# RMSNorm statistics reworked: per-token sums of squares as PSUM columns, reciprocal root on a [128, 2] tile, spread back through TensorE into PSUM

A Trainium2 kernel in raw Bass, reviewed for correctness before it was run.

## The reference

~~~python
import jax, jax.numpy as jnp
from jax import lax
import numpy as np
D_MODEL = 2048
BATCH = 1
SEQ = 256
DEPTH = 2
MIX_WIDTH = D_MODEL
EPS = 1e-6
LRU_WIDTH = MIX_WIDTH // 2
LRU_BLOCKS = 8
LRU_BLOCK_W = LRU_WIDTH // LRU_BLOCKS
CONV_W = 4
LRU_C = 8.0
MLSTM_WIDTH = MIX_WIDTH // 2
MLSTM_HEADS = 4
MLSTM_DV = MLSTM_WIDTH // MLSTM_HEADS
MLSTM_DK = MLSTM_DV // 2
MLSTM_QK = MLSTM_HEADS * MLSTM_DK
MLSTM_CHUNK = 128
AB_IN = 2 * LRU_WIDTH + 2 * MLSTM_QK + 2 * MLSTM_WIDTH + 2 * MLSTM_HEADS
SB_HEADS = 16
SB_HEAD_DIM = MIX_WIDTH // SB_HEADS
SB_BLOCK = 128
FFN_HIDDEN = ((8 * D_MODEL // 3 + 255) // 256) * 256
kernel_name = "hybrid_rglru_mlstm_stickbreaking_adaln"
def rmsnorm(x, g):
    xf = x.astype(jnp.float32)
    y = xf * lax.rsqrt(jnp.mean(xf * xf, axis=-1, keepdims=True) + EPS)
    return (y * g.astype(jnp.float32)).astype(x.dtype)
def causal_depthwise_conv(x, w, b):
    C = x.shape[-1]
    y = lax.conv_general_dilated(x, w[:, None, :], window_strides=(1,), padding=[(CONV_W - 1, 0)],
                                 dimension_numbers=("NWC", "WIO", "NWC"), feature_group_count=C)
    return y + b
def _linear_recurrence_combine(e1, e2):
    a1, b1 = e1
    a2, b2 = e2
    return a1 * a2, a2 * b1 + b2
def rglru(x, gate_w, gate_b, lam):
    B, S, _ = x.shape
    xb = x.reshape(B, S, LRU_BLOCKS, LRU_BLOCK_W)
    g = jnp.einsum("bsnd,gnde->gbsne", xb, gate_w).reshape(2, B, S, LRU_WIDTH) + gate_b[:, None, None, :]
    r = jax.nn.sigmoid(g[0])
    i = jax.nn.sigmoid(g[1])
    log_a = LRU_C * r * jax.nn.log_sigmoid(lam)
    a = jnp.exp(log_a)
    u = jnp.sqrt(-jnp.expm1(2.0 * log_a)) * (i * x)
    _, h = lax.associative_scan(_linear_recurrence_combine, (a, u), axis=1)
    return h
def mlstm_chunkwise(q, k, v, ig, fg):
    B, S, H, _ = q.shape
    L = MLSTM_CHUNK
    NC = S // L
    def chunks(t):
        t = t.reshape((B, NC, L, H) + t.shape[3:])
        return jnp.moveaxis(jnp.moveaxis(t, 1, 0), 3, 2)
    qc = chunks(q)
    kc = chunks(k * (MLSTM_DK ** -0.5))
    vc = chunks(v)
    lic = chunks(ig)
    lfc = chunks(jax.nn.log_sigmoid(fg))
    causal = jnp.tril(jnp.ones((L, L), dtype=bool))
    def step(carry, xs):
        C, n, m = carry
        qb, kb, vb, li, lf = xs
        bcum = jnp.cumsum(lf, axis=-1)
        Dm = jnp.where(causal, bcum[..., :, None] - bcum[..., None, :] + li[..., None, :], -jnp.inf)
        m_inter = bcum + m[..., None]
        m_t = jnp.maximum(m_inter, jnp.max(Dm, axis=-1))
        w_intra = jnp.exp(Dm - m_t[..., None])
        w_inter = jnp.exp(m_inter - m_t)
        s = jnp.einsum("bhtd,bhsd->bhts", qb, kb) * w_intra
        num = jnp.einsum("bhts,bhsv->bhtv", s, vb) + w_inter[..., None] * jnp.einsum("bhvd,bhtd->bhtv", C, qb)
        den = jnp.sum(s, axis=-1) + w_inter * jnp.einsum("bhd,bhtd->bht", n, qb)
        h = num / jnp.maximum(jnp.abs(den), jnp.exp(-m_t))[..., None]
        b_last = bcum[..., -1]
        gk = b_last[..., None] - bcum + li
        m_new = jnp.maximum(b_last + m, jnp.max(gk, axis=-1))
        decay = jnp.exp(b_last + m - m_new)
        wk = jnp.exp(gk - m_new[..., None])
        C_new = decay[..., None, None] * C + jnp.einsum("bhs,bhsv,bhsd->bhvd", wk, vb, kb)
        n_new = decay[..., None] * n + jnp.einsum("bhs,bhsd->bhd", wk, kb)
        return (C_new, n_new, m_new), h
    init = (jnp.zeros((B, H, MLSTM_DV, MLSTM_DK), jnp.float32),
            jnp.zeros((B, H, MLSTM_DK), jnp.float32),
            jnp.zeros((B, H), jnp.float32))
    _, hs = lax.scan(step, init, (qc, kc, vc, lic, lfc))
    return jnp.transpose(hs, (1, 0, 3, 2, 4)).reshape(B, S, H, MLSTM_DV)
def rglru_mlstm_mixer(h, w_in, w_out, conv_w, conv_b, gate_w, gate_b, lam, m_gate_b, m_norm_g):
    B, S, _ = h.shape
    f32 = jnp.float32
    proj = (h @ w_in).astype(f32)
    cuts = np.cumsum([LRU_WIDTH, LRU_WIDTH, MLSTM_QK, MLSTM_QK, MLSTM_WIDTH, MLSTM_WIDTH, MLSTM_HEADS])
    xa, ya, q, k, v, o, ig, fg = jnp.split(proj, cuts, axis=-1)
    xa = causal_depthwise_conv(xa, conv_w.astype(f32), conv_b.astype(f32))
    out_a = rglru(xa, gate_w.astype(f32), gate_b.astype(f32), lam.astype(f32)) * jax.nn.gelu(ya)
    mgb = m_gate_b.astype(f32)
    hb = mlstm_chunkwise(q.reshape(B, S, MLSTM_HEADS, MLSTM_DK), k.reshape(B, S, MLSTM_HEADS, MLSTM_DK),
                         v.reshape(B, S, MLSTM_HEADS, MLSTM_DV), ig + mgb[0], fg + mgb[1])
    hb = hb * lax.rsqrt(jnp.mean(hb * hb, axis=-1, keepdims=True) + EPS)
    hb = hb * m_norm_g.astype(f32).reshape(MLSTM_HEADS, MLSTM_DV)
    out_b = hb.reshape(B, S, MLSTM_WIDTH) * jax.nn.sigmoid(o)
    mix = jnp.concatenate([out_a, out_b], axis=-1).astype(h.dtype)
    return mix @ w_out
def _stick_breaking_block(qb, kp, vp, start):
    z = jnp.einsum("bhtd,bhsd->bhts", qb, kp) * (SB_HEAD_DIM ** -0.5)
    t_idx = start + jnp.arange(qb.shape[2])
    s_idx = jnp.arange(kp.shape[2])
    mask = s_idx[None, :] < t_idx[:, None]
    log_omb = jnp.where(mask, -jax.nn.softplus(z), 0.0)
    rev = lax.cumsum(log_omb, axis=3, reverse=True)
    log_A = jax.nn.log_sigmoid(z) + (rev - log_omb)
    A = jnp.where(mask, jnp.exp(log_A), 0.0)
    return jnp.einsum("bhts,bhsd->bhtd", A, vp)
def stick_breaking_mixer(h, w_qkv, w_out):
    B, S, _ = h.shape
    qkv = (h @ w_qkv).astype(jnp.float32).reshape(B, S, 3, SB_HEADS, SB_HEAD_DIM)
    qkv = jnp.transpose(qkv, (2, 0, 3, 1, 4))
    q, k, v = qkv[0], qkv[1], qkv[2]
    outs = []
    for start in range(0, S, SB_BLOCK):
        end = start + SB_BLOCK
        outs.append(_stick_breaking_block(q[:, :, start:end], k[:, :, :end], v[:, :, :end], start))
    o = jnp.concatenate(outs, axis=2)
    o = jnp.transpose(o, (0, 2, 1, 3)).reshape(B, S, SB_HEADS * SB_HEAD_DIM).astype(h.dtype)
    return o @ w_out
def swiglu(h, w1, w3, w2):
    return (jax.nn.silu(h @ w1) * (h @ w3)) @ w2
def setup_inputs(seed: int = 0) -> dict:
    key = jax.random.key(seed)
    ks = jax.random.split(key, 24)
    f32 = jnp.float32
    ne, no = (DEPTH + 1) // 2, DEPTH // 2
    def nrm(k, shape, scale):
        return jax.random.normal(k, shape, f32) * scale
    u = jax.random.uniform(ks[13], (ne, LRU_WIDTH), f32, 0.9, 0.999)
    mlstm_gate_b = jnp.stack([nrm(ks[14], (ne, MLSTM_HEADS), 0.1),
                              jax.random.uniform(ks[15], (ne, MLSTM_HEADS), f32, 3.0, 6.0)], axis=1)
    return {
        "x": nrm(ks[0], (BATCH, SEQ, D_MODEL), 1.0),
        "c": nrm(ks[1], (BATCH, D_MODEL), 1.0),
        "ada_w": nrm(ks[2], (DEPTH, 2, D_MODEL, 3 * D_MODEL), 0.5 * D_MODEL ** -0.5),
        "ada_b": nrm(ks[3], (DEPTH, 2, 3 * D_MODEL), 0.02),
        "norm_g": 1.0 + nrm(ks[4], (DEPTH, 2, D_MODEL), 0.02),
        "final_g": 1.0 + nrm(ks[5], (D_MODEL,), 0.02),
        "ffn_w1": nrm(ks[6], (DEPTH, D_MODEL, FFN_HIDDEN), D_MODEL ** -0.5),
        "ffn_w3": nrm(ks[7], (DEPTH, D_MODEL, FFN_HIDDEN), D_MODEL ** -0.5),
        "ffn_w2": nrm(ks[8], (DEPTH, FFN_HIDDEN, D_MODEL), FFN_HIDDEN ** -0.5),
        "ab_w_in": nrm(ks[9], (ne, D_MODEL, AB_IN), D_MODEL ** -0.5),
        "ab_w_out": nrm(ks[10], (ne, MIX_WIDTH, D_MODEL), MIX_WIDTH ** -0.5),
        "lru_conv_w": nrm(ks[11], (ne, CONV_W, LRU_WIDTH), CONV_W ** -0.5),
        "lru_conv_b": nrm(ks[12], (ne, LRU_WIDTH), 0.02),
        "lru_gate_w": nrm(ks[16], (ne, 2, LRU_BLOCKS, LRU_BLOCK_W, LRU_BLOCK_W), LRU_BLOCK_W ** -0.5),
        "lru_gate_b": nrm(ks[17], (ne, 2, LRU_WIDTH), 0.02),
        "lru_lambda": jnp.log(u) - jnp.log1p(-u),
        "mlstm_gate_b": mlstm_gate_b,
        "mlstm_norm_g": 1.0 + nrm(ks[18], (ne, MLSTM_WIDTH), 0.02),
        "sb_w_qkv": nrm(ks[19], (no, D_MODEL, 3 * SB_HEADS * SB_HEAD_DIM), D_MODEL ** -0.5),
        "sb_w_out": nrm(ks[20], (no, SB_HEADS * SB_HEAD_DIM, D_MODEL), (SB_HEADS * SB_HEAD_DIM) ** -0.5),
    }
def reference(x, c, ada_w, ada_b, norm_g, final_g, ffn_w1, ffn_w3, ffn_w2,
              ab_w_in, ab_w_out, lru_conv_w, lru_conv_b, lru_gate_w, lru_gate_b, lru_lambda,
              mlstm_gate_b, mlstm_norm_g, sb_w_qkv, sb_w_out):
    c_act = jax.nn.silu(c)
    for layer in range(DEPTH):
        j = layer // 2
        shift, scale, gate = jnp.split(c_act @ ada_w[layer, 0] + ada_b[layer, 0], 3, axis=-1)
        hn = rmsnorm(x, norm_g[layer, 0]) * (1.0 + scale[:, None, :]) + shift[:, None, :]
        if layer % 2 == 0:
            y = rglru_mlstm_mixer(hn, ab_w_in[j], ab_w_out[j], lru_conv_w[j], lru_conv_b[j],
                                  lru_gate_w[j], lru_gate_b[j], lru_lambda[j],
                                  mlstm_gate_b[j], mlstm_norm_g[j])
        else:
            y = stick_breaking_mixer(hn, sb_w_qkv[j], sb_w_out[j])
        x = x + gate[:, None, :] * y
        shift, scale, gate = jnp.split(c_act @ ada_w[layer, 1] + ada_b[layer, 1], 3, axis=-1)
        hn = rmsnorm(x, norm_g[layer, 1]) * (1.0 + scale[:, None, :]) + shift[:, None, :]
        x = x + gate[:, None, :] * swiglu(hn, ffn_w1[layer], ffn_w3[layer], ffn_w2[layer])
    return rmsnorm(x, final_g)
_drawn_inputs = setup_inputs
def setup_inputs(seed=0):
    import zlib
    import numpy as np
    out = dict(_drawn_inputs(seed))
    spreads = {}
    factors = {'norm_g': 4.498,
     'final_g': 7.544,
     'lru_conv_b': 8.0,
     'lru_gate_b': 8.0,
     'mlstm_norm_g': 27.36}
    for name, (base, spread) in spreads.items():
        noise = np.random.default_rng([zlib.crc32(name.encode()), seed]).standard_normal(out[name].shape)
        drawn = base * np.exp(spread * noise) if base else spread * noise
        out[name] = __import__('jax').numpy.asarray(drawn.astype(out[name].dtype))
    for name, factor in factors.items():
        out[name] = (out[name] * factor).astype(out[name].dtype)
    return out
~~~

## The kernel before

This version passed the check below.

Parts that the change does not touch are left out, as marked.

~~~python
from contextlib import ExitStack
import concourse.bass as bass
from concourse import mybir
ALU = mybir.AluOpType
ACT = mybir.ActivationFunctionType
AX = mybir.AxisListType
F32 = mybir.dt.float32
F32R = mybir.dt.float32r
P = 128
T = 256
D = 2048
KT = D // P
FFN = 5632
FT = FFN // P
EPS = 1e-6
HM = 4
DK = 128
DV = 256
DH = 128
LT = 8
LRU_C = 8.0
GROUPS = [16, 16, 12]
CH = 4
HALF = D // 2
HK = KT // 2
NEVER = -1e30
CREDIT = 4
EARLY = 2 * KT
UP = [2 * n // CH for n in GROUPS]
DOWN = KT // CH
FFN_BODIES = sum(UP) + DOWN * len(GROUPS)
# ... lines 32 to 37 left out
BODIES = FFN1 + FFN_BODIES
LAST_UPDATE = [None, OUT0, FFN0 + FFN_BODIES - DOWN, OUT1, BODIES - DOWN]
UPDATES = {"out0": 0, "down0": KT, "out1": KT * 4, "down1": KT * 5}
STORED = {"qk": (0, 4, 0, 4, 1.0), "o": (8, 4, 8, 4, 1.0), "x_branch": (16, 4, 16, 4, 1.0),
          "y_branch": (24, 4, 24, 4, 1.0), "q": (0, 0, 32, 8, float(DH) ** -0.5), "k": (4, 0, 36, 8, 1.0)}
TOKENS = ("v", "vs")
def run_stream(eng, body, between):
# ... lines 45 to 99 left out
    body(IN1, "q", 0, 0, 72, 2, True)
    with eng.Fori(0, 3) as g:
        b = g * 3 + (IN1 + 1)
        body(b, "k", 0, g, g * 3 + 73, 2)
# ... lines 104 to 118 left out
def split_lead(n, s):
    return n + (s + 2) // CH, (s + 2) % CH
def bass_trunk(nc, xT, c_row, wts, ada, ada_b, norm_g, wgate, conv, lru_w, lru_b, lam, gate_b, mnorm_g, out):
    with ExitStack() as ctx:
        def sb(name, shape, dt=F32):
            return ctx.enter_context(nc.sbuf_tensor(name, shape, dt))
        def sem(name):
            return ctx.enter_context(nc.semaphore(name))
        ps = ctx.enter_context(nc.psum_tensor("ps", [P, 8, 512], F32))
        x = sb("x", [P, KT, T])
        hn = sb("hn", [P, KT, 2, T], F32R)
        mid = sb("mid", [P, KT, 2, T], F32R)
        raw = sb("raw", [P, CH, D])
        whigh = sb("whigh", [P, 4, HALF], F32R)
        wlow = sb("wlow", [P, 4, HALF], F32R)
        adaw = sb("adaw", [P, 2, D])
        cact = sb("cact", [P, D])
        work = sb("work", [P, 34, T])
        mod = sb("mod", [P, 12 * KT])
        dots = sb("dots", [P, 4])
        gains = sb("gains", [P, 5, KT])
        slope = sb("slope", [P, KT])
        std = sb("std", [P, T])
        ones = sb("ones", [P, P])
        minus = sb("minus", [P, P])
        ident = sb("ident", [P, P])
        tri = sb("tri", [P, P])
        shut = sb("shut", [P, 2, P])
        pick = sb("pick", [P, HM, HM])
        epsb = sb("epsb", [P, 1])
        convw = sb("convw", [P, LT, 5])
        lrub = sb("lrub", [P, 2, LT])
        lamb = sb("lamb", [P, LT])
        lamt = sb("lamt", [P, 4, LT])
        lruc = sb("lruc", [P, 2, LT])
        mng = sb("mng", [P, 8])
        gb = sb("gb", [HM, 2])
        gcol = sb("gcol", [P, 2, HM])
        weight_loaded = [sem(f"weight_loaded{s}") for s in range(CH)]
        ada_loaded = [sem(f"ada_loaded{s}") for s in range(2)]
        names = """c_loaded norm_consts_loaded x_loaded small_loaded lru_w_loaded stored
            high_ready low_ready halves_multiplied chunks_evicted half_added half_stored
            unit_done mod_added c_ready consts_ready pick_ready
            square_step variance_ready std_ready rstd_ready slope_ready scaled_ready
            hn_high_ready hn_ready final_ready
            silu_ready hidden_product hidden_high hidden_ready
            gate_w_high gate_w_ready lam_abs lam_exp lam_ready
            gates_summed gate_halves gate_rows forget_abs forget_exp forget_log
            decay_rows gate_cols gate_cols_read m_scores_raw m_weights m_scored m_products m_floor_ready m_den_abs m_normed
            m_squared m_square_summed m_meansq m_roots m_rstd_rows m_rstd_spread o_ready m_gated m_out m_high
            conv_scaled conv_tap conv_ready lru_gates_ready lru_tanh lru_decay lru_a_ready lru_in_gated lru_root_in
            lru_roots lru_in lru_state gelu_ready lru_out lru_high mixer_low
                        s_scores s_abs s_exp1 s_log s_softplus s_masked s_logits s_probs
            s_out s_high s_low dve_chain pool_chain""".split()
        S = {n: sem(n) for n in names}
        QK, XC, X, Y = (work[:, i:i + 8, :] for i in (0, 8, 16, 24))
        GW = QK
        def flat(ap):
            return ap.rearrange("p a t -> p (a t)")
        def work_tile(i):
            return flat(work[:, bass.ds(i, 1), :])
        vtok = [flat(work[:, 16 + 4 * j:20 + 4 * j, :]) for j in range(2)]
        m_weight = flat(work[:, 24:27, :])[:, 0:T + P]
        m_score = flat(work[:, 24:27, :])[:, T + P:2 * (T + P)]
        m_floor = work[:, 27, :]
        m_square = work[:, 28:30, :]
        def m_square_sum(h):
            return std[:, :] if h == 2 else work[:, 30 + h, :]
        s_vtok = flat(work[:, 12:16, :]).rearrange("p (j n) -> p j n", j=2)
        def s_soft(w):
            return flat(work[:, 16 + 3 * w:19 + 3 * w, :]).rearrange("p (h n) -> p h n", h=2)
        def s_tmp(w):
            return flat(work[:, 22 + 3 * w:25 + 3 * w, :]).rearrange("p (h n) -> p h n", h=2)
        def row(i):
            return work[0:HM, 9 + i if i < 6 else 26 + i, :]
        gate_sum = work[0:2 * HM, 8, :]
        squares_sum = work[:, 31, :]
        square = work[:, 32, :]
        wg = mid[:, KT - 1, 0, :].rearrange("p (k h g) -> p k h g", k=KT, h=2)
        wg_raw = work[:, 30, 0:8 * KT].rearrange("p (k g) -> p k g", g=8)
        def mod_vec(i, m=slice(0, KT)):
            return mod[:, i * KT:i * KT + KT][:, m]
        def units_count(v):
            return (v + 1) * KT
        def unit_place(u):
            slot = u % 4
            if slot < 2:
                return adaw[:, slot, :], ada_loaded[slot], u // 4
            return raw[:, slot, :], weight_loaded[slot], u // 4
        EARLY_LOADS = EARLY // 4
        def weight_count(n, s):
            return (n + (EARLY_LOADS if s >= 2 else 0)) * 16 + 16
        block = ctx.enter_context(nc.Block())
        @block.sync
        def _(sp):
            sp.dma_start(cact[:, :], c_row.to_broadcast([P, D])).then_inc(S["c_loaded"], 16)
            sp.dma_start(mod[:, :], ada_b).then_inc(S["norm_consts_loaded"], 16)
            sp.dma_start(gains[:, :, :], norm_g).then_inc(S["norm_consts_loaded"], 16)
            def body(n, kind, q, i, pair, units, fresh=False, inner=None):
                for s in range(CH):
# ... lines 219 to 248 left out
        def _(pool):
            pool.memset(ones[:, :], 1.0).then_inc(S["pool_chain"], 1)
            pool.memset(minus[:, :], -1.0).then_inc(S["pool_chain"], 1)
            pool.memset(epsb[:, :], EPS).then_inc(S["consts_ready"], 1)
            pool.memset(shut[:, :, :], NEVER).then_inc(S["pool_chain"], 1)
            pool.memset(pick[:, :, :], 0.0).then_inc(S["pool_chain"], 1)
            pool.wait_ge(S["pool_chain"], 4)
            for h in range(HM):
                pool.memset(pick[:, h, h:h + 1], 1.0).then_inc(S["pick_ready"], 1)
            pool.affine_select(out=ident[:, :], in_=ones[:, :], compare_op=ALU.is_equal, fill=0.0, base=0,
                               pattern=[[-1, P]], channel_multiplier=1).then_inc(S["consts_ready"], 1)
            pool.affine_select(out=tri[:, :], in_=minus[:, :], compare_op=ALU.is_ge, fill=0.0, base=0,
                               pattern=[[-1, P]], channel_multiplier=1).then_inc(S["consts_ready"], 1)
            for j, compare in enumerate((ALU.is_gt, ALU.is_ge)):
                pool.affine_select(out=shut[:, j, :], in_=shut[:, j, :], compare_op=compare, fill=0.0, base=0,
                                   pattern=[[-1, P]], channel_multiplier=1).then_inc(S["consts_ready"], 1)
            def squares(norm):
                if norm:
                    pool.wait_ge(S["variance_ready"], norm)
                    pool.wait_ge(S["chunks_evicted"], LAST_UPDATE[norm] * CH + 1 + CREDIT)
                else:
                    pool.wait_ge(S["x_loaded"], 16)
                pool.memset(squares_sum, 0.0).then_inc(S["square_step"], 1)
                with pool.Fori(0, KT) as m:
                    xm = x[:, bass.ds(m, 1), :].rearrange("p a t -> p (a t)")
                    if norm:
                        pool.wait_ge(S["chunks_evicted"], m + LAST_UPDATE[norm] * CH + 1 + CREDIT)
                    pool.wait_ge(S["square_step"], m * 2 + 33 * norm + 1)
                    pool.tensor_tensor(square, xm, xm, ALU.mult).then_inc(S["square_step"], 1)
                    pool.wait_ge(S["square_step"], m * 2 + 33 * norm + 2)
                    pool.tensor_tensor(squares_sum, squares_sum, square, ALU.add).then_inc(S["square_step"], 1)
            def between(name, c):
                if name == "norm":
                    squares(c)
                elif name == "scores":
                    for w in range(2):
                        pool.wait_ge(S["s_softplus"], c * 2 + w + 1)
                        for h in range(2):
                            for block in (slice(0, P), slice(T, T + P)):
                                m = s_soft(w)[:, h, block]
                                pool.affine_select(out=m, in_=m, compare_op=ALU.is_gt, fill=0.0, base=0,
                                                   pattern=[[1, P]], channel_multiplier=-1).then_inc(S["s_masked"], 1)
            between("norm", 0)
            between("norm", 1)
            between("norm", 2)
            for g in range(4):
                between("scores", g)
            between("norm", 3)
            between("norm", 4)
        @block.scalar
        def _(act):
# ... lines 300 to 303 left out
                    act.activation(whigh[:, (2 * s + h) % 4, :], raw[:, s, h * HALF:(h + 1) * HALF], ACT.Copy)\
                       .then_inc(S["high_ready"], 1)
            def body(n, kind, q, i, pair, units, fresh=False, inner=None):
                for s in range(CH):
                    if units >= 0 or s < 2:
                        split(*split_lead(n, s))
                    if kind in STORED:
                        first, tiles, number, numbers, factor = STORED[kind]
                        act.wait_ge(S["halves_multiplied"], n * 8 + 2 * s + 2 + CREDIT)
                        dst = work_tile(i * tiles + (first + s))
                        act.activation(dst, ps[:, s, T:2 * T], ACT.Copy, scale=factor)\
                           .then_inc(S["half_stored"], 1)
                    if kind[:2] == "up" and s % 2:
                        act.wait_ge(S["chunks_evicted"], n * CH + s + CREDIT)
                        act.activation(work[:, 2 + s // 2, :], work[:, s // 2, :], ACT.Silu).then_inc(S["silu_ready"], 1)
                    if s == 1 and inner:
                        between(*inner)
            def norm(i):
                act.wait_ge(S["variance_ready"], i + 1)
                act.wait_ge(S["consts_ready"], 5)
                if i:
                    act.wait_ge(S["hn_ready"], KT * i)
                act.activation(std[:, :], ps[:, 7, 0:T], ACT.Sqrt, scale=1.0 / D, bias=epsb[:, 0:1]).then_inc(S["std_ready"], 1)
                if i < 4:
                    for k in range(KT):
                        act.wait_ge(S["scaled_ready"], KT * i + k + 1)
                        act.activation(hn[:, k, 0, :], work[:, k, :], ACT.Identity, bias=mod_vec(3 * i)[:, k:k + 1])\
                           .then_inc(S["hn_high_ready"], 1)
            def between(name, c):
                if name == "start":
                    act.wait_ge(S["c_loaded"], 16)
                    act.activation(cact[:, :], cact[:, :], ACT.Silu).then_inc(S["c_ready"], 1)
                    for dst, src in ((wg_raw[:, :, :], wgate), (convw[:, :, :], conv), (lrub[:, :, :], lru_b), (lamb[:, :], lam),
                                     (gb[:, :], gate_b), (mng[:, :], mnorm_g)):
                        act.dma_start(dst, src).then_inc(S["small_loaded"], 16)
                    act.wait_ge(S["small_loaded"], 16 * 6)
                    act.activation(wg[:, :, 0, :], wg_raw[:, :, :], ACT.Copy).then_inc(S["gate_w_high"], 1)
                    act.wait_ge(S["lam_abs"], 1)
                    act.activation(lamt[:, 1, :], lamt[:, 0, :], ACT.Exp, scale=-1.0).then_inc(S["lam_exp"], 1)
                elif name == "norm" and c:
                    norm(c)
# ... lines 345 to 348 left out
                elif name == "gate_rows":
                    act.wait_ge(S["forget_abs"], 1)
                    act.activation(row(2), row(1), ACT.Exp, scale=-1.0).then_inc(S["forget_exp"], 1)
                    act.wait_ge(S["forget_exp"], 1)
                    act.activation(row(2), row(2), ACT.Ln, bias=ones[0:HM, 0:1]).then_inc(S["forget_log"], 1)
                elif name == "head":
                    if c:
# ... lines 356 to 359 left out
                    if c < HM:
                        act.wait_ge(S["m_scores_raw"], c + 1)
                        act.wait_ge(S["gate_cols_read"], 1)
                        act.activation(m_weight[:, 0:T], ps[:, 4, 0:T], ACT.Exp, bias=gcol[:, 0, c:c + 1])
                        act.activation(m_weight[:, T:T + P], ps[:, 4, T:T + P], ACT.Exp, bias=gcol[:, 1, c:c + 1])\
                           .then_inc(S["m_weights"], 1)
                    if c:
                        act.wait_ge(S["m_normed"], c)
                        act.activation(m_square, work[:, c - 1:c + 4:4, :], ACT.Square).then_inc(S["m_squared"], 1)
                elif name == "head_roots":
                    act.wait_ge(S["m_meansq"], 1)
                    act.activation(row(6), ps[0:HM, 4, 0:T], ACT.Sqrt, scale=1.0 / DV, bias=epsb[0:HM, 0:1])\
                       .then_inc(S["m_roots"], 1)
                elif name == "mlstm_out":
                    act.wait_ge(S["chunks_evicted"], (IN0 + 6) * CH + CREDIT)
                    act.activation(flat(XC), flat(XC), ACT.Tanh, scale=0.5).then_inc(S["o_ready"], 1)
                    act.wait_ge(S["m_gated"], 2)
                    act.dma_start(flat(GW), lru_w).then_inc(S["lru_w_loaded"], 16)
# ... lines 378 to 380 left out
                elif name == "conv":
                    act.wait_ge(S["mixer_low"], 2)
                    act.wait_ge(S["chunks_evicted"], (IN0 + 8) * CH + CREDIT)
                    for n in range(LT):
                        act.activation(XC[:, n, :], X[:, n, :], ACT.Identity, scale=convw[:, n, 3:4],
                                       bias=convw[:, n, 4:5]).then_inc(S["conv_scaled"], 1)
                elif name == "lru":
                    act.wait_ge(S["lam_ready"], 1)
                    for n in range(4 * c, 4 * c + 4):
                        bank, a = ps[:, 4 + n % 4, :], X[:, n, :]
                        act.wait_ge(S["lru_gates_ready"], n + 1)
                        act.activation(bank[:, 0:T], bank[:, 0:T], ACT.Tanh, scale=0.5,
                                       bias=lrub[:, 0, n:n + 1]).then_inc(S["lru_tanh"], 1)
                        act.activation(bank[:, T:2 * T], bank[:, T:2 * T], ACT.Tanh, scale=0.5,
                                       bias=lrub[:, 1, n:n + 1])
                        act.wait_ge(S["lru_tanh"], n + 1)
                        act.activation(a, bank[:, 0:T], ACT.Exp, scale=lruc[:, 0, n:n + 1],
                                       bias=lruc[:, 0, n:n + 1]).then_inc(S["lru_decay"], 1)
                        act.wait_ge(S["lru_decay"], n + 1)
                        act.activation(bank[:, 0:T], bank[:, 0:T], ACT.Tanh, scale=lruc[:, 1, n:n + 1],
# ... lines 401 to 404 left out
                    for n in range(4 * c, 4 * c + 4):
                        root = ps[:, 4 + n % 4, 0:T]
                        act.wait_ge(S["lru_root_in"], n + 1)
                        act.activation(root, root, ACT.Sqrt).then_inc(S["lru_roots"], 1)
                elif name == "lru_out":
                    y = flat(Y[:, 4 * c:4 * c + 4, :])
# ... lines 411 to 415 left out
                elif name == "scores":
                    for w in range(2):
                        act.wait_ge(S["s_scores"], c * 2 + w + 1)
                        act.activation(s_tmp(w), ps[:, 4 + 2 * w:6 + 2 * w, 0:T + P], ACT.Abs).then_inc(S["s_abs"], 1)
                        act.wait_ge(S["s_abs"], c * 2 + w + 1)
                        act.activation(s_tmp(w), s_tmp(w), ACT.Exp, scale=-1.0).then_inc(S["s_exp1"], 1)
                        act.wait_ge(S["s_exp1"], c * 2 + w + 1)
                        act.activation(s_tmp(w), s_tmp(w), ACT.Ln, bias=ones[:, 0:1]).then_inc(S["s_log"], 1)
                elif name == "sums":
                    for w in range(2):
# ... lines 426 to 434 left out
        def _(dve):
            links = [0]
            def link(ins):
                links[0] += 1
                ins.then_inc(S["dve_chain"], 1)
                dve.wait_ge(S["dve_chain"], links[0])
            def split(n, s):
# ... lines 442 to 474 left out
            def body(n, kind, q, i, pair, units, fresh=False, inner=None):
                for s in range(CH):
# ... lines 477 to 492 left out
                    elif kind[:2] == "up":
                        j = s // 2
                        if s % 2 == 0:
                            sum_halves(work[:, j, :], s)
                            units_of(pair, units, s)
                        else:
                            layer = int(kind[2])
                            tile = i * 2 + j
# ... lines 501 to 512 left out
                            dve.tensor_tensor(low, work[:, 6 + j, :], high.bitcast(F32), ALU.subtract).then_inc(S["hidden_ready"], 1)
                    else:
                        update_x(n, s, kind.replace("short", ""), q, i)
                    if kind[:2] != "up":
# ... lines 517 to 521 left out
            def mixer_constants():
# ... lines 523 to 527 left out
                dve.tensor_scalar(lrub[:, :, :], lrub[:, :, :], 0.5, None, ALU.mult)
                dve.tensor_scalar(mng[:, :], mng[:, :], 0.5, None, ALU.mult)
                dve.wait_ge(S["lam_exp"], 1)
                e, t, s, s2 = lamt[:, 1, :], lamt[:, 2, :], lamt[:, 0, :], lamt[:, 3, :]
                link(dve.tensor_scalar(t, e, 2.0, None, ALU.add))
                link(dve.reciprocal(t, t))
                link(dve.tensor_tensor(s, e, t, ALU.mult))
                link(dve.tensor_tensor(s2, s, s, ALU.mult))
                link(dve.tensor_scalar(t, s2, 1.0 / 15, None, ALU.mult))
                for k in (13, 11, 9, 7, 5, 3):
                    link(dve.scalar_tensor_tensor(t, t, 1.0 / k, s2, ALU.add, ALU.mult))
                link(dve.scalar_tensor_tensor(t, t, 1.0, s, ALU.add, ALU.mult))
                link(dve.tensor_scalar(s2, lamb[:, :], 0.0, None, ALU.min))
                link(dve.scalar_tensor_tensor(t, t, -2.0, s2, ALU.mult, ALU.add))
                dve.tensor_scalar(lruc[:, 0, :], t, LRU_C / 2, None, ALU.mult)
                dve.tensor_scalar(lruc[:, 1, :], t, -LRU_C / 2, None, ALU.mult).then_inc(S["lam_ready"], 1)
            def rstd_of(i):
                dve.wait_ge(S["std_ready"], i + 1)
                dve.reciprocal(std[:, :], std[:, :]).then_inc(S["rstd_ready"], 1)
                dve.wait_ge(S["rstd_ready"], i + 1)
            def scaled(i, k):
                dve.scalar_tensor_tensor(work[:, k, :], x[:, k, :], slope[:, k:k + 1], std[:, :], ALU.mult, ALU.mult)\
                   .then_inc(S["scaled_ready"], 1)
            def low(i, k):
                dve.wait_ge(S["hn_high_ready"], KT * i + k + 1)
                dve.scalar_tensor_tensor(hn[:, k, 1, :], work[:, k, :], mod_vec(3 * i)[:, k:k + 1],
                                         hn[:, k, 0, :].bitcast(F32), ALU.add, ALU.subtract).then_inc(S["hn_ready"], 1)
            def norm(i):
                if i < 4:
                    dve.wait_ge(S["mod_added"], units_count(3 * i + 1))
                    dve.scalar_tensor_tensor(slope[:, :], mod_vec(3 * i + 1), 1.0, gains[:, i, :], ALU.add, ALU.mult)\
                       .then_inc(S["slope_ready"], 1)
                rstd_of(i)
                if i == 4:
                    for k in range(KT):
                        dve.scalar_tensor_tensor(x[:, k, :], x[:, k, :], gains[:, 4, k:k + 1], std[:, :],
                                                 ALU.mult, ALU.mult).then_inc(S["final_ready"], 1)
                    return
                dve.wait_ge(S["slope_ready"], i + KT)
                for k in range(KT):
                    scaled(i, k)
                    if k:
                        low(i, k - 1)
                low(i, KT - 1)
            def between(name, c):
                if name == "start":
                    dve.sem_inc(S["unit_done"], 2)
                    dve.sem_inc(S["chunks_evicted"], CREDIT)
                    dve.sem_inc(S["s_low"], 2)
                    dve.wait_ge(S["norm_consts_loaded"], 32)
                    dve.wait_ge(S["c_ready"], 1)
                elif name == "prologue":
                    normed = 0
                    for k in range(KT):
# ... lines 582 to 592 left out
                        dve.wait_ge(S["mod_added"], 2 * k + 2)
                        dve.scalar_tensor_tensor(slope[:, k:k + 1], mod_vec(1)[:, k:k + 1], 1.0, gains[:, 0, k:k + 1],
                                                 ALU.add, ALU.mult).then_inc(S["slope_ready"], 1)
                        if k == 7:
                            rstd_of(0)
                        for _ in range(2 if k >= 7 else 0):
                            if normed <= k:
                                dve.wait_ge(S["slope_ready"], normed + 1)
                                scaled(0, normed)
                                if normed:
# ... lines 603 to 646 left out
                elif name == "head_roots":
                    dve.wait_ge(S["m_roots"], 1)
                    dve.reciprocal(row(6), row(6)).then_inc(S["m_rstd_rows"], 1)
                elif name == "mlstm_out":
                    dve.wait_ge(S["o_ready"], 1)
# ... lines 652 to 668 left out
                elif name == "conv":
                    for back in (1, 2, 3):
                        for n in range(LT):
# ... lines 672 to 675 left out
                            dve.scalar_tensor_tensor(XC[:, n, back:T], X[:, n, 0:T - back], convw[:, n, 3 - back:4 - back],
                                                     XC[:, n, back:T], ALU.mult, ALU.add)\
                               .then_inc(S["conv_ready" if back == 3 else "conv_tap"], 1)
                elif name == "lru":
                    half = range(4 * c, 4 * c + 4)
# ... lines 681 to 719 left out
        def _(pe):
            def fresh_half(n, kind):
# ... lines 722 to 725 left out
                for kk in range(KT):
                    if kind == "out0":
                        pe.wait_ge(S["mixer_low"], kk // 4 + 1 if kk < 8 else kk - 8 + 3)
                    elif kind == "out1":
                        pe.wait_ge(S["s_low"], kk // 2 + 1 + 2)
                    else:
                        pe.wait_ge(S["hn_ready"], KT * norm + kk + 1)
                    w = slice(kk % HK * P, kk % HK * P + P)
                    for s in range(2):
# ... lines 735 to 739 left out
                        if kk % HK == HK - 1 and (s == 0 or kk == KT - 1):
                            ins.then_inc(S["halves_multiplied"], s + 1)
            def tokens_body(n, kind):
                for s in range(CH):
                    for h in range(2):
                        pe.wait_ge(S["low_ready"], n * 8 + 2 * s + h + 1)
                        half = (2 * s + h) % 4
                        for j in range(2):
# ... lines 748 to 750 left out
                            for k in range(2):
                                kk = 4 * s + 2 * h + k
                                w = slice(k * 512, k * 512 + 512)
                                for first, a, b in ((kk == 0, 0, whigh), (False, 0, wlow), (False, 1, whigh)):
                                    ins = pe.matmul(ps[:, 2 + j, :], hn[:, kk, a, tok], b[:, half, w], start=first,
                                                    stop=kk == KT - 1 and a == 1, skip_group_check=True)
                        ins.then_inc(S["halves_multiplied"], 1)
            def body(n, kind, q, i, pair, units, fresh=False, inner=None):
                if kind in TOKENS:
                    return tokens_body(n, kind)
                if fresh:
                    fresh_half(n, kind)
                src = mid if kind[:3] in ("out", "dow") else hn
                kts = GROUPS[2] if "short" in kind else KT
                for s in range(2 if fresh else 0, CH):
                    pe.wait_ge(S["chunks_evicted"], n * CH + s + 1)
                    for h in range(2):
                        pe.wait_ge(S["low_ready"], n * 8 + 2 * s + h + 1)
                        half = (2 * s + h) % 4
                        for k in range(min(HK, kts - h * HK)):
                            kk = h * HK + k
                            if kind[:4] == "down":
                                if kk >= kts - 4 or kk % 4 == 0:
                                    first = q * GROUPS[0] + int(kind[4]) * FT
                                    pe.wait_ge(S["hidden_ready"], first + (kk + 1 if kk >= kts - 4 else kk + 4))
                            w = slice(k * P, k * P + P)
                            pe.matmul(ps[:, s, :], whigh[:, half, w], src[:, kk, :, :], start=kk == 0, stop=False,
                                      skip_group_check=True)
                            ins = pe.matmul(ps[:, s, T:2 * T], wlow[:, half, w], src[:, kk, 0, :], start=False,
                                            stop=kk == kts - 1, skip_group_check=True)
                        ins.then_inc(S["halves_multiplied"], 1)
                    if s == 1 and inner:
                        between(*inner)
            def head_row(h):
                return ident[0:HM, h:h + 1].to_broadcast([HM, P])
            def between(name, c):
                if name == "start":
                    pe.sem_inc(S["halves_multiplied"], CREDIT)
                elif name == "norm":
                    pe.wait_ge(S["square_step"], 33 * c + 33)
                    pe.matmul(ps[:, 7, 0:T], ones[:, :], squares_sum, start=True, stop=True).then_inc(S["variance_ready"], 1)
                elif name == "gate_sums":
                    pe.wait_ge(S["gate_w_ready"], 1)
                    for k in range(KT):
                        pe.matmul(ps[0:2 * HM, 4, :], wg[:, k, 0, :], hn[:, k, :, :], start=k == 0, stop=False,
                                  skip_group_check=True)
                        ins = pe.matmul(ps[0:2 * HM, 4, T:2 * T], wg[:, k, 1, :], hn[:, k, 0, :], start=False,
                                        stop=k == KT - 1, skip_group_check=True)
                    ins.then_inc(S["gates_summed"], 1)
                elif name == "gate_rows":
                    pe.wait_ge(S["gate_halves"], 1)
                    for which in range(2):
                        ins = pe.matmul(ps[0:HM, 4, which * T:which * T + T], ident[0:2 * HM, HM * which:HM * which + HM], gate_sum,
                                        start=True, stop=True)
                    ins.then_inc(S["gate_rows"], 1)
                elif name == "head":
                    def causal(dst, lhs):
                        pe.matmul(dst, lhs[0], m_score[:, 0:T], start=True, stop=False, skip_group_check=True)
                        return pe.matmul(dst[:, P:T], lhs[1], m_score[:, T:T + P], start=False, stop=True, skip_group_check=True)
                    if c == 0:
                        pe.wait_ge(S["decay_rows"], 1)
                        for j in range(2):
                            ins = pe.matmul(ps[:, 6, HM * j:HM * j + HM], row(5)[:, j * P:j * P + P], ident[0:HM, 0:HM],
                                            start=True, stop=True)
                        ins.then_inc(S["gate_cols"], 1)
                        pe.wait_ge(S["chunks_evicted"], (IN0 + 2) * CH + CREDIT)
                    if c:
# ... lines 818 to 820 left out
                        if h:
                            pe.wait_ge(S["m_normed"], h)
                        pe.matmul(ps[:, 6, 0:T], head_row(h), row(7), start=True, stop=True, skip_group_check=True)
                        causal(ps[:, 6, T:2 * T], [ones[:, :]] * 2)
                        for v in range(2):
                            col = h * DV + v * P
                            ins = causal(ps[:, 7, v * T:v * T + T], [t[:, col:col + P] for t in vtok])
                        ins.then_inc(S["m_products"], 1)
                    if c < HM:
                        h = c
                        pe.matmul(ps[:, 4, 0:T], head_row(h), row(6), start=True, stop=False, skip_group_check=True)
                        pe.matmul(ps[:, 4, 0:P], ident[:, :], shut[:, 0, :], start=False, stop=True, skip_group_check=True)
                        pe.matmul(ps[:, 4, T:T + P], head_row(h), row(6)[:, P:T], start=True, stop=False, skip_group_check=True)
                        pe.matmul(ps[:, 4, T:T + P], ident[:, :], shut[:, 0, :], start=False, stop=True, skip_group_check=True)
                        q, k = work[:, h, :], work[:, 4 + h, :]
                        pe.matmul(ps[:, 5, 0:T], k[:, 0:P], q, start=True, stop=True)
                        pe.matmul(ps[:, 5, T:T + P], k[:, P:T], q[:, P:T], start=True, stop=True).then_inc(S["m_scores_raw"], 1)
                elif name == "head_roots":
# ... lines 839 to 843 left out
                    for v in range(2):
                        ins = pe.matmul(ps[0:HM, 4, 0:T], pick[:, 3, :], m_square[:, v, :], start=False, stop=v == 1,
                                        skip_group_check=True)
                    ins.then_inc(S["m_meansq"], 1)
                elif name == "mlstm_out":
                    pe.wait_ge(S["m_rstd_rows"], 1)
                    for h in range(HM):
                        ins = pe.matmul(ps[:, 4 + h // 2, h % 2 * T:h % 2 * T + T], head_row(h), row(6), start=True, stop=True)
                    ins.then_inc(S["m_rstd_spread"], 1)
                elif name == "lru":
                    pe.wait_ge(S["lru_w_loaded"], 16)
# ... lines 855 to 863 left out
                elif name == "scores":
                    pe.wait_ge(S["chunks_evicted"], (c * 3 + (IN1 + 2)) * CH + CREDIT)
                    pe.wait_ge(S["s_low"], c * 2 + 2)
                    for w in range(2):
                        for h in (2 * w, 2 * w + 1):
                            q, k = work[:, h, :], work[:, 4 + h, :]
                            pe.matmul(ps[:, 4 + h, 0:T], k[:, 0:P], q, start=True, stop=False, skip_group_check=True)
                            ins = pe.matmul(ps[:, 4 + h, T:T + P], k[:, P:T], q[:, P:T], start=False, stop=False,
                                            skip_group_check=True)
                        ins.then_inc(S["s_scores"], 1)
                elif name == "sums":
                    for w in range(2):
                        pe.wait_ge(S["s_masked"], (c * 2 + w) * 4 + 4)
                        for h in range(2):
# ... lines 878 to 882 left out
                            for block in (slice(0, P), slice(T, T + P)):
                                ins = pe.matmul(z[:, block], ident[:, :], shut[:, 1, :], start=False, stop=True, skip_group_check=True)
                        ins.then_inc(S["s_logits"], 1)
                elif name == "values":
                    pe.wait_ge(S["chunks_evicted"], (c * 3 + (IN1 + 3)) * CH + CREDIT)
                    for w in range(2):
                        pe.wait_ge(S["s_probs"], c * 2 + w + 1)
                        for h in range(2):
# ... lines 891 to 894 left out
                            ins = pe.matmul(dst[:, P:T], s_vtok[:, 1, col:col + P], probs[:, T:T + P], start=False, stop=True,
                                            skip_group_check=True)
                        ins.then_inc(S["s_out"], 1)
            run_stream(pe, body, between)
def kernel(x, c, ada_w, ada_b, norm_g, final_g, ffn_w1, ffn_w3, ffn_w2, ab_w_in, ab_w_out, lru_conv_w, lru_conv_b,
# ... lines 900 to 957 left out
    args = {name: nc.dram_tensor(name + "_dram", a.shape, mybir.dt.from_np(a.dtype), kind="ExternalInput").ap()
            for name, a in data.items()}
    out = nc.dram_tensor("out_dram", (P, KT, T), F32, kind="ExternalOutput").ap()
# ... lines 961 to 964 left out
~~~

## The change

The change shortens the serial chain at each RMSNorm. The sum over features now puts tokens on partitions, so the square root and reciprocal run on a [128, 2] tile instead of [128, 256], and two small matmuls against the identity spread the result back to every partition. The last squared tile goes straight to TensorE, which adds it to the running sum in PSUM and saves one GpSimd addition. A dummy Sqrt ahead of the wait brings the activation table load forward.

~~~diff
--- before.py
+++ after.py
@@ -137,9 +137,11 @@
         mod = sb("mod", [P, 12 * KT])
         dots = sb("dots", [P, 4])
         gains = sb("gains", [P, 5, KT])
         slope = sb("slope", [P, KT])
-        std = sb("std", [P, T])
+        rstd = sb("rstd", [P, 2])
+        warm = sb("warm", [P, 1])
+        spare = sb("spare", [P, T])
         ones = sb("ones", [P, P])
         minus = sb("minus", [P, P])
         ident = sb("ident", [P, P])
         tri = sb("tri", [P, P])
@@ -158,9 +160,9 @@
         ada_loaded = [sem(f"ada_loaded{s}") for s in range(2)]
         names = """c_loaded norm_consts_loaded x_loaded small_loaded lru_w_loaded stored
             high_ready low_ready halves_multiplied chunks_evicted half_added half_stored
             unit_done mod_added c_ready consts_ready pick_ready
-            square_step variance_ready std_ready rstd_ready slope_ready scaled_ready
+            square_step variance_ready std_ready rstd_ready rstd_spread slope_ready scaled_ready
             hn_high_ready hn_ready final_ready
             silu_ready hidden_product hidden_high hidden_ready
             gate_w_high gate_w_ready lam_abs lam_exp lam_ready
             gates_summed gate_halves gate_rows forget_abs forget_exp forget_log
@@ -182,17 +184,18 @@
         m_score = flat(work[:, 24:27, :])[:, T + P:2 * (T + P)]
         m_floor = work[:, 27, :]
         m_square = work[:, 28:30, :]
         def m_square_sum(h):
-            return std[:, :] if h == 2 else work[:, 30 + h, :]
+            return spare[:, :] if h == 2 else work[:, 30 + h, :]
         s_vtok = flat(work[:, 12:16, :]).rearrange("p (j n) -> p j n", j=2)
         def s_soft(w):
             return flat(work[:, 16 + 3 * w:19 + 3 * w, :]).rearrange("p (h n) -> p h n", h=2)
         def s_tmp(w):
             return flat(work[:, 22 + 3 * w:25 + 3 * w, :]).rearrange("p (h n) -> p h n", h=2)
         def row(i):
             return work[0:HM, 9 + i if i < 6 else 26 + i, :]
         gate_sum = work[0:2 * HM, 8, :]
+        rstd_row = ps[:, 7, 0:T]
         squares_sum = work[:, 31, :]
         square = work[:, 32, :]
         wg = mid[:, KT - 1, 0, :].rearrange("p (k h g) -> p k h g", k=KT, h=2)
         wg_raw = work[:, 30, 0:8 * KT].rearrange("p (k g) -> p k g", g=8)
@@ -268,16 +271,19 @@
                     pool.wait_ge(S["chunks_evicted"], LAST_UPDATE[norm] * CH + 1 + CREDIT)
                 else:
                     pool.wait_ge(S["x_loaded"], 16)
                 pool.memset(squares_sum, 0.0).then_inc(S["square_step"], 1)
-                with pool.Fori(0, KT) as m:
+                def squared(m):
                     xm = x[:, bass.ds(m, 1), :].rearrange("p a t -> p (a t)")
                     if norm:
                         pool.wait_ge(S["chunks_evicted"], m + LAST_UPDATE[norm] * CH + 1 + CREDIT)
-                    pool.wait_ge(S["square_step"], m * 2 + 33 * norm + 1)
+                    pool.wait_ge(S["square_step"], m * 2 + 32 * norm + 1)
                     pool.tensor_tensor(square, xm, xm, ALU.mult).then_inc(S["square_step"], 1)
-                    pool.wait_ge(S["square_step"], m * 2 + 33 * norm + 2)
+                with pool.Fori(0, KT - 1) as m:
+                    squared(m)
+                    pool.wait_ge(S["square_step"], m * 2 + 32 * norm + 2)
                     pool.tensor_tensor(squares_sum, squares_sum, square, ALU.add).then_inc(S["square_step"], 1)
+                squared(KT - 1)
             def between(name, c):
                 if name == "norm":
                     squares(c)
                 elif name == "scores":
@@ -318,13 +324,12 @@
                         act.activation(work[:, 2 + s // 2, :], work[:, s // 2, :], ACT.Silu).then_inc(S["silu_ready"], 1)
                     if s == 1 and inner:
                         between(*inner)
             def norm(i):
+                act.wait_ge(S["consts_ready"], 5)
+                act.activation(warm[:, :], epsb[:, :], ACT.Sqrt)
                 act.wait_ge(S["variance_ready"], i + 1)
-                act.wait_ge(S["consts_ready"], 5)
-                if i:
-                    act.wait_ge(S["hn_ready"], KT * i)
-                act.activation(std[:, :], ps[:, 7, 0:T], ACT.Sqrt, scale=1.0 / D, bias=epsb[:, 0:1]).then_inc(S["std_ready"], 1)
+                act.activation(rstd[:, :], ps[:, 7, 0:2], ACT.Sqrt, scale=1.0 / D, bias=epsb[:, 0:1]).then_inc(S["std_ready"], 1)
                 if i < 4:
                     for k in range(KT):
                         act.wait_ge(S["scaled_ready"], KT * i + k + 1)
                         act.activation(hn[:, k, 0, :], work[:, k, :], ACT.Identity, bias=mod_vec(3 * i)[:, k:k + 1])\
@@ -542,12 +547,12 @@
                 dve.tensor_scalar(lruc[:, 0, :], t, LRU_C / 2, None, ALU.mult)
                 dve.tensor_scalar(lruc[:, 1, :], t, -LRU_C / 2, None, ALU.mult).then_inc(S["lam_ready"], 1)
             def rstd_of(i):
                 dve.wait_ge(S["std_ready"], i + 1)
-                dve.reciprocal(std[:, :], std[:, :]).then_inc(S["rstd_ready"], 1)
-                dve.wait_ge(S["rstd_ready"], i + 1)
+                dve.reciprocal(rstd[:, :], rstd[:, :]).then_inc(S["rstd_ready"], 1)
+                dve.wait_ge(S["rstd_spread"], i + 1)
             def scaled(i, k):
-                dve.scalar_tensor_tensor(work[:, k, :], x[:, k, :], slope[:, k:k + 1], std[:, :], ALU.mult, ALU.mult)\
+                dve.scalar_tensor_tensor(work[:, k, :], x[:, k, :], slope[:, k:k + 1], rstd_row, ALU.mult, ALU.mult)\
                    .then_inc(S["scaled_ready"], 1)
             def low(i, k):
                 dve.wait_ge(S["hn_high_ready"], KT * i + k + 1)
                 dve.scalar_tensor_tensor(hn[:, k, 1, :], work[:, k, :], mod_vec(3 * i)[:, k:k + 1],
@@ -559,9 +564,9 @@
                        .then_inc(S["slope_ready"], 1)
                 rstd_of(i)
                 if i == 4:
                     for k in range(KT):
-                        dve.scalar_tensor_tensor(x[:, k, :], x[:, k, :], gains[:, 4, k:k + 1], std[:, :],
+                        dve.scalar_tensor_tensor(x[:, k, :], x[:, k, :], gains[:, 4, k:k + 1], rstd_row,
                                                  ALU.mult, ALU.mult).then_inc(S["final_ready"], 1)
                     return
                 dve.wait_ge(S["slope_ready"], i + KT)
                 for k in range(KT):
@@ -786,10 +791,19 @@
             def between(name, c):
                 if name == "start":
                     pe.sem_inc(S["halves_multiplied"], CREDIT)
                 elif name == "norm":
-                    pe.wait_ge(S["square_step"], 33 * c + 33)
-                    pe.matmul(ps[:, 7, 0:T], ones[:, :], squares_sum, start=True, stop=True).then_inc(S["variance_ready"], 1)
+                    for last, squares in enumerate((squares_sum, square)):
+                        pe.wait_ge(S["square_step"], 32 * c + 31 + last)
+                        for j in range(2):
+                            ins = pe.matmul(ps[:, 7, j:j + 1], squares[:, j * P:j * P + P], ones[:, 0:1], start=not last,
+                                            stop=bool(last), skip_group_check=True)
+                    ins.then_inc(S["variance_ready"], 1)
+                    pe.wait_ge(S["rstd_ready"], c + 1)
+                    for j in range(2):
+                        ins = pe.matmul(rstd_row[:, j * P:j * P + P], rstd[:, j:j + 1].to_broadcast([P, P]), ident[:, :],
+                                        start=True, stop=True)
+                    ins.then_inc(S["rstd_spread"], 1)
                 elif name == "gate_sums":
                     pe.wait_ge(S["gate_w_ready"], 1)
                     for k in range(KT):
                         pe.matmul(ps[0:2 * HM, 4, :], wg[:, k, 0, :], hn[:, k, :, :], start=k == 0, stop=False,
~~~

## The check

The check is the build for the chip, then a run in the instruction-level simulator with its race detector on. The run must end, and the outputs must be finite and agree with the reference within bounds. The ways it can end:

A. it passes
B. a data race: two accesses to the same memory (SBUF, PSUM or DRAM) that nothing orders, a PSUM bank conflict among them
C. a semaphore race: a wait that different increments can meet, or an increment or clear that is not ordered with a wait and can change what the wait sees
D. deadlock or hang: instructions wait on each other for ever, whether the build finds the cycle, the simulator stops, or the run times out
E. NaN or inf turns up in an output or on the way
F. wrong values: finite, but they differ from the reference by more than the check allows
G. a read of memory that was never written or still holds another tile's data, or an access out of bounds
H. the build refuses the kernel: no space, an operand or instruction that the hardware rules do not allow, or a check of the builder such as low-precision accumulation
I. the chip stops the program with an error

## The review, before the run

**Accumulation in bank 7 (least trusted).** The statistics loop in `between("norm", c)` issues four matmuls into one bank, with `start=not last`:
1. `squares_sum`, j=0: column 0, start=True.
2. `squares_sum`, j=1: column 1, start=True.
3. `square`, j=0: column 0, start=False.
4. `square`, j=1: column 1, start=False.

All four outputs cover 128 partitions of bank 7, so they share one zero region. The Trainium skill's page "PSUM — Partial Sum Buffer" says a starting matmul clears the written-bits of the whole 2 KiB bank on the quadrants it writes. It clears bits, not data.

Step 2 therefore clears the bit that step 1 set on column 0. Step 3 finds that bit clear and overwrites, while step 4 finds column 1's bit set and adds. Two accumulation groups are open at once in one bank.

After this, column 1 holds all 16 tiles. Column 0 holds only the square of tile 15, because `squares_sum` stops at tile 14 (`Fori(0, KT - 1)`). For tokens 0–127 the mean square is about 1/16 of the true value, so rstd is about 4 times too large.

The rest of the kernel relies on this same rule. `scores` writes `ps[:, 4 + h, 0:T]` with start=True and then the untouched `T:T + P` with start=False, expecting an overwrite on every trip. That passed, so the simulator clears per bank. `skip_group_check=True` silences the group check here.

The error repeats in all five norms. In the last one, `x * gains * rstd_row` scales half the output rows by about 4, which no tolerance would absorb.

**square_step counts.** Each norm gives 1 memset, 15×2 loop increments and 1 final square, which is 32. The pool waits `m * 2 + 32 * norm + 1` and `+ 2` agree with that. PE waits `32 * c + 31` (sum complete) and then `+ 32` (last square). `squared(KT - 1)` overwrites `square` only after count 31, so the last add has already read it. The next norm's memset waits `variance_ready`, which fires on the last matmul reading either buffer. Safe.

**rstd.** ACT writes it after `variance_ready`, DVE inverts it after `std_ready`, and PE reads it after `rstd_ready`. The next ACT write waits for the next `variance_ready`, which PE issues after the earlier spread matmuls. Dropping the `hn_ready` wait is therefore safe.

**Bank 7 sharing.** ACT's read of columns 0:2 precedes the spread through `std_ready` and `rstd_ready`. DVE reads `rstd_row` after `rstd_spread`. Later PE writes to bank 7 (heads, lru, scores, sums, next norm) follow work that waited on `hn_ready`. Earlier lru and score users are drained through `mixer_low` and `s_low`. No collision found.

**Spread matmuls.** The output is the sum over k of rstd[k, j]·ident[k, n], which is rstd[n, j] on all partitions. Each of these two groups is complete in one instruction, so the second start clears only bits and leaves the first block's data. The broadcast stationary operand has a precedent in `head_row`.

**Deadlock.** PE now blocks on `rstd_ready` inside the norm. DVE needs only `std_ready` first, which ACT gives after `variance_ready`. In the prologue DVE reaches `rstd_of(0)` at k=7, and the visible steps before it need nothing from PE. No cycle found.

**Operands and space.** DVE takes one PSUM input, which is allowed. The N=1 fp32 matmul is legal. `spare` replaces `std` for `m_square_sum(2)`. SBUF totals about 212.8 KB per partition with 32-byte padding, against about 212,992 bytes usable. That is tight but fits.

**NaN.** All of rstd is written, and the roots take positive sums plus epsilon. Fourfold larger activations should stay finite.

Chances: A 3%, B 2%, C 1%, D 2%, E 3%, F 86%, G 1%, H 2%, I 0%.

Forecast: F

## The result

The version gave wrong values.

~~~text
output 0 (1, 256, 2048): relative error 2.724e+00 (under 2e-2 is asked for); farthest at (0, 25, 29): -241.71461486816406 for 10.482370376586914
~~~

## The repair

A later version passed the same check. Against the failing version:

~~~diff
--- before.py
+++ after.py
@@ -789,20 +789,20 @@
             def head_row(h):
                 return ident[0:HM, h:h + 1].to_broadcast([HM, P])
             def between(name, c):
                 if name == "start":
                     pe.sem_inc(S["halves_multiplied"], CREDIT)
                 elif name == "norm":
                     for last, squares in enumerate((squares_sum, square)):
                         pe.wait_ge(S["square_step"], 32 * c + 31 + last)
                         for j in range(2):
-                            ins = pe.matmul(ps[:, 7, j:j + 1], squares[:, j * P:j * P + P], ones[:, 0:1], start=not last,
-                                            stop=bool(last), skip_group_check=True)
+                            ins = pe.matmul(ps[:, 7, j:j + 1], squares[:, j * P:j * P + P], ones[:, 0:1], start=last + j == 0,
+                                            stop=last == 1, skip_group_check=True)
                     ins.then_inc(S["variance_ready"], 1)
                     pe.wait_ge(S["rstd_ready"], c + 1)
                     for j in range(2):
                         ins = pe.matmul(rstd_row[:, j * P:j * P + P], rstd[:, j:j + 1].to_broadcast([P, P]), ident[:, :],
                                         start=True, stop=True)
                     ins.then_inc(S["rstd_spread"], 1)
                 elif name == "gate_sums":
                     pe.wait_ge(S["gate_w_ready"], 1)
                     for k in range(KT):
~~~

## Why

The fault is in the four statistics matmuls of the `norm` branch. They write two columns of one PSUM bank, `ps[:, 7, j:j + 1]`, with `start=not last`. The outer loop runs over `squares_sum` and then `square`, and the inner loop over j. The order is therefore:

1. `squares_sum`, j=0, start=True. The bank's written-bits are cleared, column 0 receives the sum of tiles 0 to 14, and its bit is set.
2. `squares_sum`, j=1, start=True. The bits are cleared again, so column 0 keeps its data but loses its bit. Column 1 receives its sum, and its bit is set.
3. `square`, j=0, start=False. Column 0's bit is clear, so the square of tile 15 overwrites the sum of tiles 0 to 14.
4. `square`, j=1, start=False. Column 1's bit is set, so tile 15 is added as intended.

That a starting matmul clears bits over a whole 2 KiB bank on the quadrants it writes is stated by the Trainium skill's page "PSUM — Partial Sum Buffer". All four outputs have 128 partitions and lie in bank 7, so they share that region.

Column 0 carries tokens 0–127, because its stationary operand is `squares[:, 0:P]`. Its mean square is taken over 128 of 2048 features but still scaled by `1.0 / D`. If the features share the energy evenly, that is 1/16 of the right value, and the reciprocal root is about 4 times too large. Tokens 128–255 have all 16 tiles in their sums, but the mixers are causal and read the earlier tokens, so their values change as well.

The message fits. The farthest element is token 25, which belongs to column 0. It is -241.7 against 10.48, about 23 times too large in magnitude and of the other sign. The last norm alone would give a positive factor near 4. The four earlier norms are wrong too, so the residual stream itself has moved.

The relative error of 2.724 also fits if it is a ratio of norms, which is not shown. If half the rows were 4 times too large, the ratio would be sqrt(0.5 · 9) = 2.12 with their direction unchanged, and sqrt(0.5 · 17) = 2.92 with a direction unrelated to the right one.

The line of the repair that matters is `start=last + j == 0`. Only the first of the four matmuls now starts. It clears the bank's bits, whichever of them earlier matmuls in bank 7 left set. The second matmul finds column 1's bit clear, so it overwrites and sets the bit. The third and fourth find both bits set and add. This cures the arithmetic. It does not hide anything, since `skip_group_check=True` was there before and after.

The other edit, `stop=last == 1`, has the same value as `stop=bool(last)` and plays no part. The spread matmuls keep `start=True` for both j. They are unaffected because each finishes its block in one instruction, so only bits are lost there and nothing is added later.

The evidence does not include the contents of bank 7 or an error per token. That the incomplete sums belong to rows 0–127 rests on the code and on the one element printed.

## On a chip

The same harm is to be expected on the chip: the skill's page "PSUM — Partial Sum Buffer" reports, as measured on trn2, that a second starting matmul in a bank and quadrant makes the first group's next matmul overwrite its partial sum, with no error raised. Only a comparison against a reference would show it. The failing version was run in the simulator only.

## The review in hindsight

The review named both the cause and the letter. The deciding step was to write the four matmuls out in issue order and follow column 0's bit: "Step 2 therefore clears the bit that step 1 set on column 0. Step 3 finds that bit clear and overwrites".

It also tested whether the simulator follows the bank-wide rule. It pointed to `scores`, which starts `0:T` and then writes `T:T + P` with start=False in a version known to pass. `scores` itself had written those columns on the previous trip, so without a bank-wide clear the new scores would be added to old data. That closed the main way in which the forecast could have been wrong.

Two points are weaker. The consequence was put as output rows scaled "by about 4", while the printed element is off by about 23 times with the sign reversed. The review said that all five norms are wrong but did not carry the effect through the layers. The SBUF total sets "212.8 KB" against "212,992 bytes usable", which mixes units and leaves the margin unclear. The run reached its outputs, so space was not the trouble.

## What to carry to other kernels

When several accumulation chains share a PSUM bank and a 32-partition quadrant, list their matmuls in issue order and follow the written-bits, because a start clears the bits of the whole bank on the quadrants it writes and not only of its own columns. If the chains are interleaved over disjoint columns, set start only on the first matmul issued in that bank, and check that its output touches every quadrant the others use and that no other matmul writes their columns in between; the others then overwrite at first touch because their bits are clear. Several starts in one bank lose bits but no data when each output is complete in one instruction, so look for any later start=False on columns written before the last start. Where `skip_group_check=True` is set, do this check by hand.
